# A change to a kernel

A Trainium2 kernel in Tile. Each change is traced through the code before it is run; then its result is given, and at the end why.

## The inputs

From the reference program:

~~~python
D_MODEL = 1024
BATCH = 1
SEQ = 512
DEPTH = 2
MEM_LEN = 256
D_FF = 2816
CONV_CH = 256
CONV_W = 31
SC_CH = 256
SC_W = 3
N_HEADS = 8
HEAD_DIM = 64
ATT_W = N_HEADS * HEAD_DIM
IDX_HEADS = 4
IDX_DIM = 64
TOPK_MAX = 256
Q_BLOCK = 128
ROPE_THETA = 10000.0
XA_HEADS = 4
XA_DIM = D_MODEL // XA_HEADS
MIX_W = CONV_CH + SC_CH + ATT_W
SPLIT_SIZES = (CONV_CH, CONV_CH,
               SC_CH, SC_CH, SC_CH,
               ATT_W, ATT_W, ATT_W,
               IDX_HEADS * IDX_DIM, IDX_DIM, IDX_HEADS)
N_IN = sum(SPLIT_SIZES)
SPLIT_POINTS = tuple(int(v) for v in np.cumsum(SPLIT_SIZES)[:-1])
IDX_SCALE = (IDX_HEADS ** -0.5) * (IDX_DIM ** -0.5)
RET_HEADS = 4
RET_QK_DIM = 64
RET_V_DIM = 128
RET_CHUNK = 128
DIFF_HEADS = 4
DIFF_HEAD_DIM = 64
DIFF_V_DIM = 2 * DIFF_HEAD_DIM
FFN_HIDDEN = ((int(math.ceil(8 * D_MODEL / 3)) + 255) // 256) * 256
NORM_EPS = 1e-6
RET_Q_W = RET_HEADS * RET_QK_DIM
RET_V_W = RET_HEADS * RET_V_DIM
DIFF_V_W = DIFF_HEADS * DIFF_V_DIM
def setup_inputs(seed=0):
    out = dict(first_inputs(seed))
    for name, value in second_inputs(seed + 1).items():
        if name != "x":
            out[name + "_2"] = value
    return out
def setup_inputs(seed=0):
    import zlib
    import numpy as np
    out = dict(_drawn_inputs(seed))
    spreads = {}
    factors = {'ffn1_norm': 3.291,
     'conf_ln_g': 4.903,
     'conf_ln_b': 4.841,
     'xa_norm': 8.0,
     'mem_norm': 8.0,
     'ffn2_norm': 5.337,
     'final_norm': 3.314,
     'ret_norm_2': 17.005,
     'diff_norm_2': 12.894,
     'ffn_norm_2': 2.979,
     'final_norm_2': 8.119}
    for name, (base, spread) in spreads.items():
        noise = np.random.default_rng([zlib.crc32(name.encode()), seed]).standard_normal(out[name].shape)
        drawn = base * np.exp(spread * noise) if base else spread * noise
        out[name] = __import__('jax').numpy.asarray(drawn.astype(out[name].dtype))
    for name, factor in factors.items():
        out[name] = (out[name] * factor).astype(out[name].dtype)
    return out
~~~

## The kernel

This version passes the check below. Parts that the changes do not touch are left out, as marked.

~~~python
import math
import os
from contextlib import ExitStack
import numpy as np
import concourse.bass as bass
from concourse import mybir
F32 = mybir.dt.float32
F32R = mybir.dt.float32r
I32 = mybir.dt.int32
AF = mybir.ActivationFunctionType
ALU = mybir.AluOpType
AX = mybir.AxisListType
P = 128
T = 512
D = 1024
KT = 8
F = 2816
FT = 22
MEM = 256
NB = 4
EPS = 1e-6
LN_EPS = 1e-5
NEG = -1.0e30
TAKEN = -3.0e38
TOPK = 128
PARTS = ((0, 12), (12, 10))
CHUNK = 1024
NA, NC, NRAW, NHL = 18, 26, 3, 3
def cut(K, N, kc, nc_, k_parts=None):
    out = []
    for k0, kn in k_parts or ((0, K // P),):
        for c0 in range(0, N, nc_):
            cn = min(nc_, N - c0)
            for k in range(k0, k0 + kn, kc):
                out.append((k, min(kc, k0 + kn - k), c0, cn))
    return out
def pack(W, pieces):
    return np.concatenate([
        W[k * P:(k + n) * P, c0:c0 + cn].reshape(n, P, cn).transpose(1, 0, 2).reshape(-1)
        for k, n, c0, cn in pieces])
GU_CUT = cut(D, 2 * F, 4, 256)
DN_CUT = cut(F, D, 4, 256, PARTS)
SQ_CUT = cut(D, D, 4, 256)
IDX_CUT = cut(D, 324, 2, 324)
TOK_CUT = cut(D, 512, 2, 512)
CONV_CUT = cut(D, 1280, 4, 256)
MK_CUT = SQ_CUT
MV_CUT = cut(D, D, 2, 512)
# ... lines 49 to 54 stand in the diff
    for k, kn, c0, cn in cuts:
        gs.setdefault(c0, []).append((at, k, kn, cn))
        at += P * kn * cn
    gs = list(gs.items())
    return [gs[:lead]] + [[g] for g in gs[lead:]]
def plan():
    def ffn(gu, dn):
        return [q for i in range(len(PARTS)) for q in ((gu, *GU_PART[i], 1), (dn, *DN_PART[i], 1))]
    out = []
    for l in range(2):
        out += ffn(f"ffn1_gu{l}", f"ffn1_down{l}")
        out += [(f"w_idx{l}", IDX_CUT, 0, 1), (f"w_k{l}", TOK_CUT, 0, 1), (f"w_q{l}", TOK_CUT, 0, 1), (f"w_v{l}", TOK_CUT, 0, 1),
                (f"w_conv{l}", CONV_CUT, 0, 1), (f"xa_wk{l}", MK_CUT, 0, 1), (f"xa_wv{l}", MV_CUT, 0, 1),
                (f"w_out{l}", SQ_CUT, 0, 2), (f"xa_wq{l}", SQ_CUT, 0, 1), (f"xa_wo{l}", SQ_CUT, 0, 2)]
# ... lines 69 to 75 stand in the diff
class Rows:
    def __init__(self, net, s, n, w=T, dt=F32R):
        self.per = 2 * T // w
        self.w = w
        self.tiles = [None] * ((n + self.per - 1) // self.per)
        self.net, self.s, self.dt = net, s, dt
    def slot(self, i):
        if self.tiles[i] is None:
            self.tiles[i] = self.net.C(self.s, [P, self.per, self.w], self.dt)
        return self.tiles[i]
    def __call__(self, j):
        return self.slot(j // self.per)[:, j % self.per]
class Two:
    def __init__(self, net, s, n, w=T):
        self.hi, self.lo = Rows(net, s + "h", n, w), Rows(net, s + "l", n, w)
class Norm:
    def __init__(self, net, g, first=None):
        self.net, self.g, self.first = net, g, first
        self.x = Two(net, "x", KT)
        self.S = self.S1 = None
    def feed(self, js):
        net, nc = self.net, self.net.nc
        for j in js:
            net.split(net.X[:, j], self.x.hi(j), self.x.lo(j), scale=self.g(j))
        for j in js:
            if self.S is None:
                self.S = net.A("S")
                nc.scalar.activation(out=self.S, in_=net.X[:, j], func=AF.Square)
            else:
                q = net.A("sq")
                nc.scalar.activation(out=q, in_=net.X[:, j], func=AF.Square)
                nc.vector.tensor_tensor(out=self.S, in0=self.S, in1=q, op=ALU.add)
            if self.first is not None:
                if self.S1 is None:
                    self.S1 = net.A("S1")
                    nc.scalar.activation(out=self.S1, in_=net.X[:, j], func=AF.Square, scale=self.first(j))
                else:
                    q = net.A("sq")
                    nc.scalar.activation(out=q, in_=net.X[:, j], func=AF.Square, scale=self.first(j))
                    nc.vector.tensor_tensor(out=self.S1, in0=self.S1, in1=q, op=ALU.add)
    def stats(self):
        net, nc = self.net, self.net.nc
        yield 3.0
        self.rcol = net.pool.tile([P, NB], F32, name=net.name("rcol"), tag="rcol", bufs=3)
        pc = net.columns(self.S)
        if self.first is None:
            net.rsqrt(pc, D, NB, self.rcol)
        else:
            pc1 = net.columns(self.S1)
            r1 = net.pool.tile([P, NB], F32, name=net.name("rcol"), tag="rcol", bufs=3)
            net.rsqrt(pc, D, NB, r1)
            v = net.small("v1", NB)
            nc.vector.tensor_tensor(out=v, in0=pc1, in1=r1, op=ALU.mult)
            nc.vector.tensor_tensor(out=v, in0=v, in1=r1, op=ALU.mult)
            net.rsqrt(v, D, NB, self.rcol)
            nc.vector.tensor_tensor(out=self.rcol, in0=self.rcol, in1=r1, op=ALU.mult)
# ... lines 132 to 134 left out
            for j in range(KT):
                x = net.X[:, j]
                nc.vector.scalar_tensor_tensor(out=x, in0=x, scalar=self.first(j), in1=RB1, op0=ALU.mult, op1=ALU.mult)
        yield 2.0
        self.RB = net.pool.tile([P, T], F32, name=net.name("RB"), tag="RB", bufs=1)
        net.spread(self.rcol, self.RB)
    def start(self):
        self.gen = self.net.spawn(self.stats())
    def ready(self):
        self.net.finish(self.gen)
        return self.rcol, self.RB
class Net:
    def __init__(self, ctx, tc, h):
        self.tc, self.nc, self.h = tc, tc.nc, h
        self.pool = ctx.enter_context(tc.tile_pool(name="sb", bufs=1))
        self.psum = ctx.enter_context(tc.tile_pool(name="ps", bufs=8, space=bass.MemoryType.PSUM))
# ... lines 151 to 153 left out
        self.todo = [(name, ps[i][0], ps[i][2], ps[i][3]) for name, cuts, at, lead in plan() for now in turns_of(cuts, at, lead)
                     for i in range(len(now[0][1])) for _, ps in now]
        self.ahead = []
    def name(self, s):
        self.n += 1
        return f"{s}_{self.n}"
    def const(self, shape, s, dt=F32):
        return self.pool.tile(shape, dt, name=s, tag=s, bufs=1)
    def A(self, s="a", shape=(P, T), dt=F32):
        return self.pool.tile(list(shape), dt, name=self.name(s), tag="A", bufs=NA)
    def C(self, s, shape, dt=F32R):
        return self.pool.tile(list(shape), dt, name=self.name(s), tag="C", bufs=NC)
    def small(self, s, n, bufs=24):
        return self.pool.tile([P, n], F32, name=self.name(s), tag="small", bufs=bufs)
    def bank(self, s="ps"):
        return self.psum.tile([P, T], F32, name=self.name(s), tag="ps", bufs=8)
    def spawn(self, gen, at=0.0):
        e = [gen, self.clk + at]
        self.bg.append(e)
        return e
# ... lines 174 to 179 left out
    def resume(self, e):
        try:
            e[1] = max(e[1], self.clk) + next(e[0])
        except StopIteration:
            self.bg = [x for x in self.bg if x is not e]
    def finish(self, e):
        while any(x is e for x in self.bg):
            n = min(self.bg, key=lambda x: x[1])
            self.clk = max(self.clk, n[1])
            self.resume(n)
    def flush(self):
        while self.bg:
            self.finish(self.bg[0])
    def mm(self, out, l, r, start, stop):
        self.nc.tensor.matmul(out, l, r, start=start, stop=stop)
        n = 1
        for d in r.shape[1:]:
            n *= d
        self.clk += max(0.107 if l.shape[-1] > 64 else 0.056, n / 2400.0) + 0.0025
    def mm3(self, out, lh, ll, rh, rl, start, stop):
# ... lines 200 to 205 stand in the diff
    def fetch(self, name, at, kn, cn):
        nc = self.nc
        sz = kn * cn
        raw = self.pool.tile([P, CHUNK], F32, name=self.name("wr"), tag="wraw", bufs=NRAW)
        src = self.h[name][at:at + P * sz].rearrange("(p s) -> p s", p=P)
        nc.sync.dma_start(raw[:, :sz], src)
        hi = self.pool.tile([P, CHUNK], F32R, name=self.name("wh"), tag="whi", bufs=NHL)
        lo = self.pool.tile([P, CHUNK], F32R, name=self.name("wl"), tag="wlo", bufs=NHL)
        nc.scalar.copy(hi[:, :sz], raw[:, :sz])
        eng = nc.gpsimd if name.startswith(LO_NAMES) else nc.vector
        eng.tensor_tensor(out=lo[:, :sz], in0=raw[:, :sz], in1=hi[:, :sz].bitcast(F32), op=ALU.subtract)
        v = "p (k c) -> p k c"
        return hi[:, :sz].rearrange(v, k=kn), lo[:, :sz].rearrange(v, k=kn)
    def look(self, n):
        while len(self.ahead) <= n and self.todo:
            p = self.todo.pop(0)
            self.ahead.append((p[:2], self.fetch(*p)))
    def piece(self, name, at):
        self.look(AHEAD)
        key, parts = self.ahead.pop(0)
        assert key == (name, at), (key, name, at)
        return parts
    def gemm_t(self, name, cuts, x, evac, n=T, at=0, lead=1, gate=None):
        for now in turns_of(cuts, at, lead):
            banks = [[self.bank() for _ in range(ps[0][3] // P)] for _, ps in now]
            for i in range(len(now[0][1])):
                if gate is not None:
                    gate(i)
                for (c0, ps), bk in zip(now, banks):
                    off, k0, kn, cn = ps[i]
                    wh, wl = self.piece(name, off)
                    for kk in range(kn):
                        k = k0 + kk
                        for t, b in enumerate(bk):
                            s = slice(t * P, (t + 1) * P)
                            self.mm3(b[:, :n], wh[:, kk, s], wl[:, kk, s], x.hi(k), x.lo(k),
                                     i == 0 and kk == 0, i == len(ps) - 1 and kk == kn - 1)
                        self.tick()
# ... lines 244 to 251 stand in the diff
                for kk in range(kn):
                    k = k0 + kk
                    for b in range(nblk):
                        s = slice(b * P, (b + 1) * P)
                        self.mm3(banks[b][:, :cn], x.hi(k)[:, s], x.lo(k)[:, s], wh[:, kk], wl[:, kk],
                                 i == 0 and kk == 0, i == len(ps) - 1 and kk == kn - 1)
                    self.tick()
            evac(c0, banks)
    def split(self, src, hi, lo, scale=None):
        nc = self.nc
        if scale is None:
            nc.scalar.copy(hi, src)
            nc.vector.tensor_tensor(out=lo, in0=src, in1=hi.bitcast(F32), op=ALU.subtract)
        else:
            nc.scalar.activation(out=hi, in_=src, func=AF.Copy, scale=scale)
            nc.vector.scalar_tensor_tensor(out=lo, in0=src, scalar=scale, in1=hi.bitcast(F32), op0=ALU.mult, op1=ALU.subtract)
    def rsqrt(self, src, n, w, out):
# ... lines 269 to 271 left out
        nc.scalar.activation(out=s, in_=src, func=AF.Sqrt, scale=1.0 / n, bias=self.eps)
        nc.vector.tensor_scalar(out=v, in0=src, scalar1=1.0 / n, scalar2=EPS, op0=ALU.mult, op1=ALU.add)
# ... lines 274 to 278 left out
        nc.vector.tensor_scalar(out=t, in0=t, scalar1=-0.5, scalar2=1.5, op0=ALU.mult, op1=ALU.add)
        nc.vector.tensor_tensor(out=out, in0=y, in1=t, op=ALU.mult)
    def columns(self, S):
        nb = S.shape[-1] // P
        pc = self.bank("pc")
# ... lines 284 to 287 left out
    def spread(self, rcol, out, nb=NB):
        pr = self.bank("pr")
        for b in range(nb):
            self.turn(pr[:, b * P:(b + 1) * P], rcol[:, b:b + 1].to_broadcast([P, P]))
        self.nc.scalar.copy(out, pr[:, :nb * P])
# ... lines 293 to 295 left out
    def add_x(self, norm, scale=None, last=True):
        def evac(c, banks):
            nc = self.nc
            for i, ps in enumerate(banks):
                x = self.X[:, c + i]
                if scale is None:
                    nc.vector.tensor_tensor(out=x, in0=ps, in1=x, op=ALU.add)
                else:
                    nc.vector.scalar_tensor_tensor(out=x, in0=ps, scalar=scale, in1=x, op0=ALU.mult, op1=ALU.add)
            if last and norm is not None:
                norm.feed([c, c + 1])
                if c == KT - 2:
                    norm.start()
        return evac
    def ffn(self, norm, nxt, wgu, wdn, scale):
        nc = self.nc
        for part, (f0, fn) in enumerate(PARTS):
            H = Two(self, "H", fn)
            def evac(c, banks, f0=f0, H=H):
                _, RB = norm.ready()
                f = c // 2 - f0
                g = self.A("g")
                nc.vector.tensor_tensor(out=g, in0=banks[0], in1=RB, op=ALU.mult)
                nc.scalar.activation(out=g, in_=g, func=AF.Silu)
                u = self.A("u")
                nc.vector.tensor_tensor(out=u, in0=banks[1], in1=RB, op=ALU.mult)
                nc.vector.tensor_tensor(out=u, in0=u, in1=g, op=ALU.mult)
                self.split(u, H.hi(f), H.lo(f))
            cuts, at = GU_PART[part]
            self.gemm_t(wgu, cuts, norm.x, evac, at=at)
            cuts, at = DN_PART[part]
            self.gemm_t(wdn, cuts, H, self.add_x(nxt, None if scale == 1.0 else scale, part == len(PARTS) - 1), at=at)
    def rope_tables(self):
        nc = self.nc
        pos = self.const([P, NB], "pos", I32)
        nc.sync.dma_start(pos, self.h["positions"])
        posf = self.small("posf", NB)
# ... lines 333 to 335 left out
        ang = self.A("ang", [P, NB, 32])
        for b in range(NB):
            nc.vector.tensor_scalar(out=ang[:, b], in0=inv, scalar1=posf[:, b:b + 1], scalar2=None, op0=ALU.mult)
        k = self.A("k", [P, NB, 32])
        M = 12582912.0
        nc.vector.tensor_scalar(out=k, in0=ang, scalar1=1.0 / (2 * math.pi), scalar2=M, op0=ALU.mult, op1=ALU.add)
# ... lines 342 to 361 left out
    def rope(self, src, b, nh, rcol, extra=0):
# ... lines 363 to 377 left out
        ps = self.bank("pt")
# ... lines 379 to 385 left out
    def mixer(self, l, norm, nxt):
# ... lines 387 to 390 left out
        K, Q = Two(self, "k", 4), Two(self, "q", 4)
        V = Two(self, "v", 4)
        masks = [self.causal[:, 384:]]
        works = []
        done = {}
        def index(rows):
# ... lines 397 to 401 left out
            for b in range(1, NB):
                nk = (b + 1) * P
                w = self.pool.tile([P, nk], F32, name=self.name("work"), tag=f"work{b}", bufs=1)
                qs = slice(b * P, (b + 1) * P)
# ... lines 406 to 429 left out
        def evac_idx(_, banks):
            rcol, _ = norm.ready()
# ... lines 432 to 443 left out
        def taker(dst, s):
            def evac(_, banks):
# ... lines 446 to 450 left out
        def evac_v(_, banks):
            for b, ps in enumerate(banks):
                self.split(ps, V.hi(b), V.lo(b), scale=norm.rcol[:, b:b + 1])
            self.finish(done["q"])
            done["v"] = True
        M, Y = Two(self, "m", 4), Two(self, "y", 4)
        done["Y"] = Y
        st = {}
# ... lines 459 to 512 left out
        def evac_conv(c, banks):
            RB = norm.RB
# ... lines 515 to 543 left out
        def gate(i):
            self.finish(done["dsa"] if i == 0 else done["conv"])
        class Both:
            hi = staticmethod(lambda k: Y.hi(k) if k < 4 else M.hi(k - 4))
            lo = staticmethod(lambda k: Y.lo(k) if k < 4 else M.lo(k - 4))
        self.gemm_t(f"w_out{l}", SQ_CUT, Both, self.add_x(nxt), lead=2, gate=gate)
    def dsa(self, Q, K, V, masks, Y):
# ... lines 551 to 553 left out
        def score(hd, b, e, at, sums):
            nk = (b + 1) * P
            s = slice(64 * (hd % 2), 64 * (hd % 2) + 64)
            qs = slice(b * P, (b + 1) * P)
# ... lines 558 to 567 left out
        def scores(hd):
            st = state[hd] = {}
# ... lines 570 to 577 left out
        def turns(hd):
            st = state[hd]
            st["big"] = [self.C("pt", [P, 4, 2, P]) for _ in range(2)]
            st["small"] = [self.A("pu", [P, 3 * P], F32R) for _ in range(2)]
            for b in (3, 2):
                pt = self.bank("ptr")
                for i in range(b + 1):
                    self.turn(pt[:, i * P:(i + 1) * P], st[b][:, i * P:(i + 1) * P])
                self.split(pt[:, :(b + 1) * P].rearrange("p (k c) -> p k c", c=P), st["big"][0][:, :b + 1, b - 2], st["big"][1][:, :b + 1, b - 2])
                yield 0
            pt = self.bank("ptr")
            for i in range(3):
                self.turn(pt[:, i * P:(i + 1) * P], st[1][:, i * P:(i + 1) * P])
            self.split(pt[:, :3 * P], *st["small"])
            yield 0
        def values(hd):
            st = state.pop(hd)
            pair = hd // 2
            if hd % 2:
                state["po", pair] = self.bank("po")
                rows, d = slice(0, P), slice(P * pair, P * pair + P)
            else:
                rows, d = slice(0, 64), slice(P * pair, P * pair + 64)
            po = state["po", pair]
            bh, bl = st["big"]
            sh, sl = st["small"]
            for kb in range(2):
                self.mm3(po[rows, kb * P:256], V.hi(kb)[:, d], V.lo(kb)[:, d], sh[:, 2 * P * kb:256 + P * kb], sl[:, 2 * P * kb:256 + P * kb], kb == 0, kb == 1)
            for kb in range(4):
                j = 0 if kb < 3 else 1
                r = [t[:, kb, j:].rearrange("p j c -> p (j c)") for t in (bh, bl)]
                self.mm3(po[rows, 256 + j * P:], V.hi(kb)[:, d], V.lo(kb)[:, d], r[0], r[1], kb == 0, kb == 3)
            if hd % 2 == 0:
                po = state.pop(("po", pair))
                self.split(po, Y.hi(pair), Y.lo(pair))
# ... lines 613 to 624 left out
    def memory_rows(self):
        raw = Rows(self, "mraw", KT, MEM, F32)
# ... lines 627 to 629 left out
    def memory_stats(self):
        nc = self.nc
        raw = self.memory_rows()
# ... lines 633 to 645 left out
    def memory_norm(self, l, G):
        nc = self.nc
        raw = self.memory_rows()
# ... lines 649 to 656 left out
    def memory(self, l, G):
        K = Two(self, "mk", KT, MEM)
        V = Two(self, "mv", 2, D)
        def evac_k(c, banks):
            for i, ps in enumerate(banks):
                self.split(ps[:, :MEM], K.hi(c + i), K.lo(c + i))
        def evac_v(c0, banks):
            for b, ps in enumerate(banks):
                self.split(ps, V.hi(b)[:, c0:c0 + T], V.lo(b)[:, c0:c0 + T])
        self.gemm_t(f"xa_wk{l}", MK_CUT, G, evac_k, n=MEM)
        self.gemm_tok(f"xa_wv{l}", MV_CUT, G, evac_v, nblk=2)
        self.memkv = K, V
    def cross(self, l, norm, nxt):
        nc = self.nc
        K, V = self.memkv
        heads = {}
        class O:
            hi = staticmethod(lambda k: heads[k // 2].hi(k % 2))
            lo = staticmethod(lambda k: heads[k // 2].lo(k % 2))
        def head(hd, q):
            yield 2.0
            pts = []
            for half in range(2):
                ps = self.bank("pcs")
                psv = ps.rearrange("p (b m) -> p b m", m=MEM)
                for bb in range(2):
                    b = 2 * half + bb
                    qs = slice(b * P, (b + 1) * P)
                    for i in range(2):
                        self.mm3(psv[:, bb], q.hi(i)[:, qs], q.lo(i)[:, qs], K.hi(2 * hd + i), K.lo(2 * hd + i), i == 0, i == 1)
# ... lines 687 to 691 left out
                for bb in range(2):
                    nc.scalar.activation(out=ev[:, bb], in_=psv[:, bb], func=AF.Exp, bias=nm[:, bb:bb + 1], accum_out=sums[:, bb:bb + 1])
# ... lines 694 to 696 left out
                pts.append(ev)
                yield 1.5
            yield 1.5
            th, tl = [], []
            for kb in range(2):
                pt = self.bank("pct")
                for b in range(NB):
                    self.turn(pt[:, b * P:(b + 1) * P], pts[b // 2][:, b % 2, kb * P:(kb + 1) * P])
                a, c = self.A("cth", dt=F32R), self.A("ctl", dt=F32R)
                self.split(pt, a, c)
                th.append(a)
                tl.append(c)
                yield 1.0
            yield 1.0
            heads[hd] = o = Two(self, "o", 2)
            for i in range(2):
                po = self.bank("pco")
                d = slice(256 * hd + 128 * i, 256 * hd + 128 * i + 128)
                for kb in range(2):
                    self.mm3(po, V.hi(kb)[:, d], V.lo(kb)[:, d], th[kb], tl[kb], kb == 0, kb == 1)
                self.split(po, o.hi(i), o.lo(i))
                yield 0.5
        gens = {}
        def evac(c, banks):
            hd = c // 2
            _, RB = norm.ready()
            q = Two(self, "cq", 2)
            for i, ps in enumerate(banks):
                t = self.A("cqt")
                nc.vector.scalar_tensor_tensor(out=t, in0=ps, scalar=0.0625, in1=RB, op0=ALU.mult, op1=ALU.mult)
                self.split(t, q.hi(i), q.lo(i))
            gens[hd] = self.spawn(head(hd, q))
        def gate(i):
            for hd in (2 * i, 2 * i + 1):
                self.finish(gens[hd])
        self.gemm_t(f"xa_wq{l}", SQ_CUT, norm.x, evac)
        self.gemm_t(f"xa_wo{l}", SQ_CUT, O, self.add_x(nxt), lead=2, gate=gate)
    def lam(self, l):
        nc = self.nc
        v = self.A("lam", [P, 4, 64])
        nc.sync.dma_start(v, self.h["lambdas"][l:l + 1].to_broadcast([P, 4, 64]))
        d = self.small("ld", 2)
        for i in range(2):
            p = self.A("lp", [P, 64])
            nc.vector.tensor_tensor(out=p, in0=v[:, 2 * i], in1=v[:, 2 * i + 1], op=ALU.mult)
            nc.vector.tensor_reduce(out=d[:, i:i + 1], in_=p, axis=AX.X, op=ALU.add)
# ... lines 743 to 745 left out
        nc.vector.scalar_tensor_tensor(out=out, in0=d[:, 0:1], scalar=init, in1=d[:, 1:2], op0=ALU.add, op1=ALU.subtract)
# ... lines 747 to 749 left out
    def block2(self, l, norm, nxt):
        nc = self.nc
        x = norm.x
        lam, dgain = self.lam(l)
        def t_evac(two):
            def evac(c, banks):
                _, RB = norm.ready()
                for i, ps in enumerate(banks):
                    t = self.A("t2")
# ... lines 759 to 779 stand in the diff
            pt = self.bank("pf")
            for i in range(4):
                self.turn(pt[:, i * P:(i + 1) * P], o[:, i * P:(i + 1) * P])
            s = slice(b * P, (b + 1) * P)
# ... lines 784 to 796 stand in the diff
            def first(hd):
                tab = self.A("tab")
                nc.sync.dma_start(tab, self.h["decay"][hd])
# ... lines 800 to 824 stand in the diff
                c = second(hd - 1) if hd else iter(())
                for _ in range(4):
                    for g in (a, c):
                        for d in g:
                            yield d
                            break
            while "gate" not in done:
                yield 1.0
            done["fin"] = []
            for b in range(NB):
# ... lines 835 to 874 stand in the diff
                rs = self.small("rs", 2)
                nc.vector.reciprocal(out=rs, in_=sums)
                c1 = self.small("c1", 1)
                nc.vector.tensor_scalar(out=c1, in0=rs[:, 1:2], scalar1=lam, scalar2=-1.0, op0=ALU.mult, op1=ALU.mult)
                nc.scalar.activation(out=es[0][:, :nk], in_=es[0][:, :nk], func=AF.Copy, scale=rs[:, 0:1])
                nc.vector.scalar_tensor_tensor(out=es[0][:, :nk], in0=es[1][:, :nk], scalar=c1, in1=es[0][:, :nk], op0=ALU.mult, op1=ALU.add)
                st[b, hd] = es[0]
            def turns(b, hd):
                e = st[b, hd]
                pt = self.bank("ptr")
                for i in range(b + 1):
                    self.turn(pt[:, i * P:(i + 1) * P], e[:, i * P:(i + 1) * P])
                th, tl = self.A("th", dt=F32R), self.A("tl", dt=F32R)
                self.split(pt[:, :(b + 1) * P], th[:, :(b + 1) * P], tl[:, :(b + 1) * P])
# ... lines 889 to 918 stand in the diff
        n2 = Norm(self, self.gain("ffn_norm_2", l))
        cuts, at = WO2_PART[1]
        self.gemm_t(f"w_out_2{l}", cuts, Fd, self.add_x(n2), at=at)
        self.ffn(n2, nxt, f"w_gu_2{l}", f"w_down_2{l}", 1.0)
    def last(self):
        nc = self.nc
        g = self.gain("final_norm_2")
        rcol = self.small("rl", NB)
        self.rsqrt(self.columns(self.fin.S), D, NB, rcol)
        RB = self.A("RBl")
        self.spread(rcol, RB)
# ... lines 930 to 933 left out
    def run(self, stop=99):
        nc = self.nc
        self.X = self.const([P, KT, T], "X")
# ... lines 937 to 953 left out
        def later():
            yield 40.0
            self.causal = self.const([P, T], "causal")
# ... lines 957 to 962 left out
        self.spawn(later())
# ... lines 964 to 971 left out
        for i, (nm, l) in enumerate(names):
            if i + 1 < len(names):
                todo.append((nm, l, lambda: Norm(self, G(*names[i + 1]))))
        def mid():
# ... lines 976 to 979 left out
            return Norm(self, lambda j: t[:, j:j + 1], first=g1)
        norm = n0
        for i, (nm, l) in enumerate(names):
# ... lines 983 to 985 left out
            if nm == "ffn1_norm":
                self.ffn(norm, nxt, f"ffn1_gu{l}", f"ffn1_down{l}", 0.5)
            elif nm == "mix_norm":
                self.mixer(l, norm, nxt)
            elif nm == "xa_norm":
                self.cross(l, norm, nxt)
            else:
                self.ffn(norm, nxt, f"ffn2_gu{l}", f"ffn2_down{l}", 0.5)
            norm = nxt
            if i + 1 == stop:
                break
        else:
            nxt = Norm(self, G("attn_norm_2", 1))
            self.block2(0, norm, nxt if stop > 10 else None)
            if stop > 10:
                self.fin = Fin(self)
                self.block2(1, nxt, self.fin)
# ... lines 1003 to 1007 left out
class Fin(Norm):
    def __init__(self, net):
        self.net, self.S = net, None
    def feed(self, js):
        net, nc = self.net, self.net.nc
        for j in js:
            q = net.A("sq")
            nc.scalar.activation(out=q, in_=net.X[:, j], func=AF.Square)
            if self.S is None:
                self.S = q
            else:
                nc.vector.tensor_tensor(out=self.S, in0=self.S, in1=q, op=ALU.add)
    def start(self):
        pass
TOPK_STEP = 1.1
TAP_STEP = 0.8
# ... lines 1024 to 1032 stand in the diff
GAINS += [("final_norm", 0), ("final_norm_2", 0)]
def tables():
    q = np.arange(P)[:, None]
    c = np.arange(T)[None, :] - 384
    dist = (q - c).astype(np.float64)
    causal = np.where(dist >= 0, 0.0, NEG).astype(np.float32)
    alibi = np.stack([np.where(dist >= 0, -8.0 * 2.0 ** (-2 * (h + 1)) * dist, NEG) for h in range(4)], axis=1).astype(np.float32)
    gam = np.float32(1.0) - np.exp2(np.float32(-5.0) - np.arange(4, dtype=np.float32))
    rel = np.arange(T)[None, :] - np.arange(P)[:, None]
    decay = np.stack([np.where(rel >= 0, 0.125 * float(g) ** np.maximum(rel, 0), 0.0) for g in gam]).astype(np.float32)
    inv = np.float64(10000.0) ** (-np.arange(0, 64, 2, dtype=np.float64) / 64)
    inv = np.broadcast_to(inv.astype(np.float32), (P, 32)).copy()
    return dict(causal=causal, alibi=alibi, decay=decay, inv_freq=inv, ident=np.eye(P, dtype=np.float32))
def layout(a):
    out = {}
    def feat(v):
        return np.ascontiguousarray(v.reshape(v.shape[0] // P, P).T)
    def xt(v):
        return np.ascontiguousarray(v.T.reshape(KT, P, v.shape[0]).transpose(1, 0, 2))
    out["x"] = xt(a["x"][0])
    out["mem"] = xt(a["mem"][0])
    out["positions"] = np.ascontiguousarray(a["positions"][0].reshape(NB, P).T)
    out["gains"] = np.concatenate([feat(a[n][l] if a[n].ndim == 2 else a[n]) for n, l in GAINS], axis=1)
    out["head_gains"] = np.ascontiguousarray(np.concatenate([a["ret_norm_2"], a["diff_norm_2"]]).T)
    out["lambdas"] = np.ascontiguousarray(np.stack([a[f"lambda_{n}_2"] for n in ("q1", "k1", "q2", "k2")], axis=1))
    conv = np.zeros((2, P, 2, 40), np.float32)
    for l in range(2):
        for i in range(2):
            s = slice(i * P, (i + 1) * P)
            conv[l, :, i, :31] = a["conf_dw"][l][:, s].T
# ... lines 1063 to 1065 left out
            conv[l, :, i, 34:37] = a["sc_dw"][l][:, s].T
    out["conv"] = conv
    def pairs(g, u):
        return np.stack([g.reshape(D, FT, P), u.reshape(D, FT, P)], axis=2).reshape(D, 2 * F)
    for l in range(2):
        for n in ("ffn1", "ffn2"):
            out[f"{n}_gu{l}"] = pack(pairs(a[f"{n}_w_gate"][l], a[f"{n}_w_up"][l]), GU_CUT)
            out[f"{n}_down{l}"] = pack(a[f"{n}_w_down"][l], DN_CUT)
        w = a["w_in"][l]
        av, ag, bg, cg, bh, q, k, v, qi, ki, wi = np.split(w, np.cumsum([256, 256, 256, 256, 256, 512, 512, 512, 256, 64]), axis=1)
        out[f"w_idx{l}"] = pack(np.concatenate([qi, ki, wi], axis=1), IDX_CUT)
        out[f"w_q{l}"] = pack(q, TOK_CUT)
        out[f"w_k{l}"] = pack(k, TOK_CUT)
        out[f"w_v{l}"] = pack(v, TOK_CUT)
        out[f"w_conv{l}"] = pack(np.concatenate([ag, av, cg, bh, bg], axis=1), CONV_CUT)
        wo = a["w_out"][l]
        out[f"w_out{l}"] = pack(np.concatenate([wo[512:], wo[:512]]), SQ_CUT)
        out[f"xa_wq{l}"] = pack(a["xa_wq"][l], SQ_CUT)
        out[f"xa_wk{l}"] = pack(a["xa_wkv"][l][:, :D], MK_CUT)
        out[f"xa_wv{l}"] = pack(a["xa_wkv"][l][:, D:], MV_CUT)
        out[f"xa_wo{l}"] = pack(a["xa_wo"][l], SQ_CUT)
# ... lines 1087 to 1093 stand in the diff
        wo = a["w_out_2"][l]
        out[f"w_out_2{l}"] = np.concatenate([pack(wo[i:i + 512], WO2_PART[0][0]) for i in (0, 512)])
        out[f"w_gu_2{l}"] = pack(pairs(a["w_gate_2"][l], a["w_up_2"][l]), GU_CUT)
        out[f"w_down_2{l}"] = pack(a["w_down_2"][l], DN_CUT)
    out.update(tables())
    return out
def build(arrays, stop=99):
    import concourse.bacc as _bacc
# ... lines 1102 to 1104 left out
    for name, v in arrays.items():
        h[name] = nc.dram_tensor("in_" + name, v.shape, mybir.dt.from_np(v.dtype), kind="ExternalInput").ap()
    h["out"] = nc.dram_tensor("out_t", [P, KT, T], F32, kind="ExternalOutput").ap()
# ... lines 1108 to 1110 left out
def kernel(**inputs):
    from concourse.bass_utils import run_bass_kernel_spmd as _run
    arrays = layout({n: np.ascontiguousarray(v) for n, v in inputs.items()})
    nc = build(arrays)
    r = _run(nc, [{"in_" + n: v for n, v in arrays.items()}], core_ids=[0])
    o = r.results[0]["out_t"]
    return np.ascontiguousarray(o.transpose(2, 1, 0).reshape(1, T, D))
~~~

## The check

Each version is built for the chip and then run in the instruction-level simulator with its race detector on. The run must end, and the outputs must be finite and agree with the reference within bounds. A version can fail by a data race, a semaphore race, a deadlock, NaN or inf, wrong values, a read of memory that it has not written, or a refusal by the build. The simulator fills memory that was never written with NaN and refuses most reads of bytes that still belong to an earlier tile. Tile gives a tile its slot at its first write; tiles of one tag take their slots in the order in which the code first writes them, while other ready work may be reordered; a deadlock over slots is found when the kernel is built. The race detector takes semaphore waits and drains, with what follows from them, as order. Queue order serves between TensorE's matmuls and transposes, except in the row-tile case below; on another engine it does not order a compute instruction's write after an earlier compute instruction's read, whatever the distance. It also counts as data races, when nothing orders them, two engines on one PSUM bank and 32-partition quadrant, reads included; two matmuls from different row tiles of one tiling mode into one bank and quadrant; and two Pool instructions in which different Q7 cores both read or both write the same 16 partitions, the cores being counted from each operand's start partition. A wait on an engine's compute instruction covers its earlier compute instructions. Most reads of SBUF or PSUM bytes last written under another tensor's name are refused, padding included.

## Change 1, to the kernel above

~~~diff
--- before.py
+++ after.py
@@ -49,6 +49,7 @@
 RQK_CUT = cut(D, 512, 4, 256)
 GU_PART = [([c for c in GU_CUT if f0 * 256 <= c[2] < (f0 + fn) * 256], f0 * D * 256) for f0, fn in PARTS]
 DN_PART = [([(k - f0, kn, c0, cn) for k, kn, c0, cn in DN_CUT if f0 <= k < f0 + fn], f0 * P * D) for f0, fn in PARTS]
+HALVES = [(RQK_CUT[2 * i:2 * i + 2], 256 * D * i) for i in range(2)]
 WO2_PART = [(cut(512, D, 4, 256), 0), (cut(512, D, 4, 256), 512 * D)]
 def turns_of(cuts, at=0, lead=1):
     gs = {}
@@ -69,7 +70,7 @@
         out += ffn(f"ffn2_gu{l}", f"ffn2_down{l}")
     for l in range(2):
         out += [(f"w2_rqk{l}", RQK_CUT, 0, 1), (f"w2_rv{l}", TOK_CUT, 0, 1), (f"w2_rg{l}", TOK_CUT, 0, 1),
-                (f"w2_dq{l}", RQK_CUT, 0, 1), (f"w2_dk{l}", RQK_CUT, 0, 1), (f"w2_dv{l}", TOK_CUT, 0, 1),
+                *((f"w2_{s}{l}", *q, 1) for q in HALVES for s in ("dv", "dk", "dq")),
                 *((f"w_out_2{l}", *q, 1) for q in WO2_PART)]
         out += ffn(f"w_gu_2{l}", f"w_down_2{l}")
     return out
@@ -200,6 +201,10 @@
         self.mm(out, lh, rh, start, False)
         self.mm(out, lh, rl, False, False)
         self.mm(out, ll, rh, False, stop)
+    def mm3s(self, ps):
+        for i, (x, y) in enumerate(((0, 0), (0, 1), (1, 0))):
+            for out, *lr in ps:
+                self.mm(out, lr[x], lr[2 + y], i == 0, i == 2)
     def turn(self, out, src):
         self.nc.tensor.transpose(out, src, self.ident)
         self.clk += 0.109
@@ -244,8 +249,8 @@
             gate = None
             for (c0, ps), bk in zip(now, banks):
                 evac(c0 // P, bk)
-    def gemm_tok(self, name, cuts, x, evac, nblk=NB):
-        for (c0, ps), in turns_of(cuts):
+    def gemm_tok(self, name, cuts, x, evac, nblk=NB, at=0):
+        for (c0, ps), in turns_of(cuts, at):
             banks = [self.bank() for _ in range(nblk)]
             for i, (off, k0, kn, cn) in enumerate(ps):
                 wh, wl = self.piece(name, off)
@@ -759,21 +764,24 @@
                     nc.vector.tensor_tensor(out=t, in0=ps, in1=RB, op=ALU.mult)
                     self.split(t, two.hi(c + i), two.lo(c + i))
             return evac
-        def v_evac(two):
+        def v_evac(vs, nh):
             def evac(_, banks):
                 for b, ps in enumerate(banks):
-                    self.split(ps, two.hi(b), two.lo(b), scale=norm.rcol[:, b:b + 1])
+                    if vs[b] is None:
+                        vs[b] = self.C("vv", [P, 4, 2, P]) if nh == 4 else (self.C("vv", [P, 2, 2, 2, P]) if b % 2 == 0 else None)
+                    t = vs[b] if nh == 4 else vs[b - b % 2][:, b % 2]
+                    self.split(ps[:, :nh * P].rearrange("p (h d) -> p h d", d=P), t[:, :, 0], t[:, :, 1], scale=norm.rcol[:, b:b + 1])
             return evac
-        def finish(po, gain_col, two, b, gate=None):
+        def finish(raw, gain_col, two, b, gate=None):
             ss = self.small("ss", 4)
             junk = self.A("junk", [P, P])
             for hd in range(4):
-                nc.scalar.activation(out=junk, in_=po[:, hd * P:(hd + 1) * P], func=AF.Square, accum_out=ss[:, hd:hd + 1])
+                nc.scalar.activation(out=junk, in_=raw[:, hd * P:(hd + 1) * P], func=AF.Square, accum_out=ss[:, hd:hd + 1])
             r = self.small("r", 4)
             self.rsqrt(ss, 128, 4, r)
             o = self.A("o")
             v = "p (h d) -> p h d"
-            nc.vector.tensor_tensor(out=o.rearrange(v, d=P), in0=po.rearrange(v, d=P), in1=r.unsqueeze(2).to_broadcast([P, 4, P]), op=ALU.mult)
+            nc.vector.tensor_tensor(out=o.rearrange(v, d=P), in0=raw.rearrange(v, d=P), in1=r.unsqueeze(2).to_broadcast([P, 4, P]), op=ALU.mult)
             if gate is not None:
                 nc.vector.tensor_tensor(out=o, in0=o, in1=gate, op=ALU.mult)
             yield 4.0
@@ -784,13 +792,17 @@
             v = pt.rearrange(v, d=P)
             for i in range(2):
                 self.split(v[:, 2 * i:2 * i + 2], two.hi.slot(i)[:, :, s], two.lo.slot(i)[:, :, s], scale=gain_col)
-        QK, U = Two(self, "rqk", 4), Two(self, "rv", 4)
+        QK, U = Two(self, "rqk", 4), [None] * NB
         gate = Rows(self, "gate", 4, T, F32)
         O, Fd = Two(self, "ro", 4), Two(self, "do", 4)
         done = {}
+        def weigh(out, th, tl, v, start, stop):
+            self.mm(out, th, v, start, False)
+            self.mm(out[:, 0], tl, v[:, 0], False, stop)
         def g_evac(_, banks):
             for b, ps in enumerate(banks):
                 nc.scalar.activation(out=gate(b), in_=ps, func=AF.Silu, scale=norm.rcol[:, b:b + 1])
+            done["gate"] = True
         def ret():
             raws = Rows(self, "raw", NB, T, F32)
             ths = {}
@@ -800,25 +812,27 @@
                 s = slice(64 * (hd % 2), 64 * (hd % 2) + 64)
                 for kb in range(NB):
                     nq = T - kb * P
-                    ps = self.bank("prs")
+                    ps = self.bank("prs")[:, :nq]
                     ks = slice(kb * P, (kb + 1) * P)
-                    self.mm3(ps[:, :nq], QK.hi(2 + hd // 2)[s, ks], QK.lo(2 + hd // 2)[s, ks], QK.hi(hd // 2)[s, kb * P:], QK.lo(hd // 2)[s, kb * P:], True, True)
+                    self.mm3(ps, QK.hi(2 + hd // 2)[s, ks], QK.lo(2 + hd // 2)[s, ks], QK.hi(hd // 2)[s, kb * P:], QK.lo(hd // 2)[s, kb * P:], True, True)
                     e = self.A("re")
-                    nc.vector.tensor_tensor(out=e[:, :nq], in0=ps[:, :nq], in1=tab[:, :nq], op=ALU.mult)
+                    nc.vector.tensor_tensor(out=e[:, :nq], in0=ps, in1=tab[:, :nq], op=ALU.mult)
                     th, tl = self.A("rth", dt=F32R), self.A("rtl", dt=F32R)
                     self.split(e[:, :nq], th[:, :nq], tl[:, :nq])
                     ths[hd, kb] = th, tl
                     yield RET_STEP
             def second(hd):
-                po = self.bank("pro")
-                d = slice(P * hd, P * hd + P)
                 for b in range(NB):
-                    o = po[:, b * P:(b + 1) * P]
+                    if b % 2 == 0:
+                        po = self.bank("pro").rearrange("p (b t d) -> p b t d", t=2, d=P)
                     for kb in range(b + 1):
                         ks = slice((b - kb) * P, (b - kb + 1) * P)
                         th, tl = ths[hd, kb]
-                        self.mm3(o, th[:, ks], tl[:, ks], U.hi(kb)[:, d], U.lo(kb)[:, d], kb == 0, kb == b)
-                    nc.scalar.copy(raws(b)[:, d], o)
+                        weigh(po[:, b % 2], th[:, ks], tl[:, ks], U[kb][:, hd], kb == 0, kb == b)
+                    if b % 2:
+                        o = raws.slot(b // 2)[:, :, P * hd:P * hd + P]
+                        nc.scalar.copy(o, po[:, :, 0])
+                        nc.vector.tensor_tensor(out=o, in0=po[:, :, 1], in1=o, op=ALU.add)
                     yield RET_STEP / 2
             for hd in range(5):
                 a = first(hd) if hd < 4 else iter(())
@@ -835,40 +849,29 @@
                 done["fin"].append(self.spawn(finish(raws(b), self.hg[:, l:l + 1], O, b, gate=gate(b))))
                 yield 1.5
         self.gemm_t(f"w2_rqk{l}", RQK_CUT, x, t_evac(QK))
-        self.gemm_tok(f"w2_rv{l}", TOK_CUT, x, v_evac(U))
+        self.gemm_tok(f"w2_rv{l}", TOK_CUT, x, v_evac(U, 4))
         done["ret"] = self.spawn(ret(), 2.0)
         self.gemm_tok(f"w2_rg{l}", TOK_CUT, x, g_evac)
-        done["gate"] = True
-        Q, K, V = Two(self, "dq", 4), Two(self, "dk", 4), Two(self, "dv", 4)
-        self.gemm_t(f"w2_dq{l}", RQK_CUT, x, t_evac(Q))
-        def evac_k(c, banks):
-            self.finish(done["ret"])
-            t_evac(K)(c, banks)
-        self.gemm_t(f"w2_dk{l}", RQK_CUT, x, evac_k)
-        for e in done["fin"]:
-            self.finish(e)
+        Q, K = Two(self, "dq", 4), Two(self, "dk", 4)
+        V = [[None] * NB, [None] * NB]
         tabs = Rows(self, "tabs", 4, T, F32)
-        def evac_v(c0, banks):
-            v_evac(V)(c0, banks)
-            for i in range(2):
-                nc.sync.dma_start(tabs.slot(i), self.h["alibi"][:, 2 * i:2 * i + 2])
-        self.gemm_tok(f"w2_dv{l}", TOK_CUT, x, evac_v)
-        def diff():
-            items = [(b, hd) for b in DIFF_ORDER for hd in range(4)]
+        draw = Rows(self, "draw", NB, T, F32)
+        fin = []
+        def diff(pair):
+            items = [(b, hd) for b in DIFF_ORDER for hd in (2 * pair, 2 * pair + 1)]
             st = {}
-            fin = []
             def scores(b, hd):
                 nk = (b + 1) * P
                 qs = slice(b * P, (b + 1) * P)
                 sums = self.small("sums", 2)
                 es = []
-                for j in range(2):
-                    s = slice(64 * j, 64 * j + 64)
-                    ps = self.bank("psc")
-                    self.mm3(ps[:, :nk], Q.hi(hd)[s, qs], Q.lo(hd)[s, qs], K.hi(hd)[s, :nk], K.lo(hd)[s, :nk], True, True)
+                pss = [self.bank("psc")[:, :nk] for _ in range(2)]
+                self.mm3s([(pss[j], Q.hi(hd)[s, qs], Q.lo(hd)[s, qs], K.hi(hd)[s, :nk], K.lo(hd)[s, :nk])
+                           for j, s in enumerate((slice(0, 64), slice(64, P)))])
+                for j, ps in enumerate(pss):
                     e = self.A("e")
                     nmax = self.small("nm", 1)
-                    nc.vector.tensor_tensor_reduce(out=e[:, :nk], in0=ps[:, :nk], in1=tabs(hd)[:, T - nk:], scale=-0.125, scalar=3.0e38,
+                    nc.vector.tensor_tensor_reduce(out=e[:, :nk], in0=ps, in1=tabs(hd)[:, T - nk:], scale=-0.125, scalar=3.0e38,
                                                    op0=ALU.add, op1=ALU.min, accum_out=nmax)
                     nc.scalar.activation(out=e[:, :nk], in_=e[:, :nk], func=AF.Exp, scale=-1.0, bias=nmax, accum_out=sums[:, j:j + 1])
                     es.append(e)
@@ -889,30 +892,50 @@
                 st[b, hd] = th, tl
             def values(b, hd):
                 th, tl = st.pop((b, hd))
-                if hd == 0:
-                    st["po", b] = self.bank("po")
+                j = hd % 2
+                if j == 0:
+                    st["po", b] = self.bank("po").rearrange("p (h t d) -> p h t d", t=2, d=P)
                 po = st["po", b]
-                d = slice(P * hd, P * hd + P)
                 for kb in range(b + 1):
                     ks = slice(kb * P, (kb + 1) * P)
-                    self.mm3(po[:, d], th[:, ks], tl[:, ks], V.hi(kb)[:, d], V.lo(kb)[:, d], kb == 0, kb == b)
-                if hd == 3:
-                    fin.append(self.spawn(finish(st.pop(("po", b)), dgain, Fd, b), 0.5))
+                    weigh(po[:, j], th[:, ks], tl[:, ks], V[pair][kb - kb % 2][:, kb % 2, j], kb == 0, kb == b)
+                if j:
+                    po = st.pop(("po", b))
+                    o = draw(b)[:, 256 * pair:256 * pair + 256].rearrange("p (h d) -> p h d", d=P)
+                    nc.scalar.copy(o, po[:, :, 0])
+                    nc.vector.tensor_tensor(out=o, in0=po[:, :, 1], in1=o, op=ALU.add)
+                    if pair:
+                        fin.append(self.spawn(finish(draw(b), dgain, Fd, b), 0.5))
             n = len(items)
-            for i in range(n + 4):
+            lag = DIFF_LAG
+            for i in range(n + 2 * lag):
                 if i < n:
                     scores(*items[i])
-                    yield DIFF_STEP
-                if 0 <= i - 2 < n:
-                    turns(*items[i - 2])
-                    yield DIFF_STEP
-                if 0 <= i - 4 < n:
-                    values(*items[i - 4])
-                    yield DIFF_STEP
+                    yield DIFF_STEP[pair]
+                if 0 <= i - lag < n:
+                    turns(*items[i - lag])
+                    yield DIFF_STEP[pair]
+                if 0 <= i - 2 * lag < n:
+                    values(*items[i - 2 * lag])
+                    yield DIFF_STEP[pair]
             for e in fin:
                 while any(e is z for z in self.bg):
                     yield 0.5
-        done["diff"] = self.spawn(diff(), 1.0)
+        for pair, (cuts, at) in enumerate(HALVES):
+            self.gemm_tok(f"w2_dv{l}", cuts, x, v_evac(V[pair], 2), at=at)
+            if pair == 0:
+                self.finish(done["ret"])
+            def evac_q(c, banks):
+                if pair:
+                    self.finish(done["diff"])
+                t_evac(Q)(c, banks)
+                nc.sync.dma_start(tabs.slot(pair), self.h["alibi"][:, 2 * pair:2 * pair + 2])
+            self.gemm_t(f"w2_dk{l}", cuts, x, t_evac(K), at=at)
+            if pair == 0:
+                for e in done["fin"]:
+                    self.finish(e)
+            self.gemm_t(f"w2_dq{l}", cuts, x, evac_q, at=at)
+            done["diff"] = self.spawn(diff(pair), 1.0)
         cuts, at = WO2_PART[0]
         self.gemm_t(f"w_out_2{l}", cuts, O, self.add_x(None, last=False), at=at)
         self.finish(done["diff"])
@@ -1024,9 +1047,10 @@
 TAPS = 26
 TAP_WAIT = True
 DSA_STEP = 1.2
-DIFF_STEP = 0.8
+DIFF_STEP = (1.5, 0.5)
+DIFF_LAG = 2
 DIFF_ORDER = (3, 2, 1, 0)
-RET_STEP = 2.0
+RET_STEP = 1.0
 LO_NAMES = ("w_k", "w_q", "w_v", "w_conv", "xa_wk", "xa_wv")
 AHEAD = 2
 GAINS = [(n, l) for n in ("ffn1_norm", "mix_norm", "xa_norm", "mem_norm", "ffn2_norm", "attn_norm_2", "ffn_norm_2") for l in range(2)]
@@ -1087,7 +1111,7 @@
         rq, rk, rv, rg, dq, dk, dv = np.split(a["w_in_2"][l], np.cumsum([256, 256, 512, 512, 512, 512]), axis=1)
         out[f"w2_dq{l}"] = pack(dq, RQK_CUT)
         out[f"w2_dk{l}"] = pack(dk, RQK_CUT)
-        out[f"w2_dv{l}"] = pack(dv, TOK_CUT)
+        out[f"w2_dv{l}"] = pack(dv, RQK_CUT)
         out[f"w2_rqk{l}"] = pack(np.concatenate([rq, rk], axis=1), RQK_CUT)
         out[f"w2_rv{l}"] = pack(rv, TOK_CUT)
         out[f"w2_rg{l}"] = pack(rg, TOK_CUT)
~~~

### Trace

1. Hunks in order.
 - `HALVES` is new: the two column halves of `RQK_CUT`, with DRAM offsets.
 - `plan` streams `dv`, `dk`, `dq` per half.
 - `mm3s` is new: it interleaves products over several outputs.
 - `gemm_tok` gains `at`.
 - `v_evac` writes C tiles that hold hi and lo side by side.
 - `finish` reads SBUF rows for both callers.
 - `U` becomes a list; `weigh` is new; `done["gate"]` moves into `g_evac`.
 - `first` slices its bank early; `second` uses one bank per two query blocks and sums two column groups into `raws`.
 - `diff` runs per pair, with `draw`, `tabs` per pair and a new bank layout.
 - Step constants change; `dv` is packed with `RQK_CUT`.

2. Does the weight stream match its consumers? `cut(D, 512, 4, 256)` gives (0,4,0,256), (4,4,0,256), (0,4,256,256), (4,4,256,256). Each piece has 128·4·256 = 131072 elements, so half 1 begins at 262144 = `256 * D * 1`. `turns_of(cuts, at)` starts its counter there, so both the plan and `gemm_tok` use keys 262144 and 393216. Plan order dv0, dk0, dq0, dv1, dk1, dq1 equals the order of the calls, and `assert key == (name, at)` holds. A piece is 1024 elements per partition, equal to `CHUNK`. `dv` is packed with the same cut.

3. Shapes in `v_evac`. For `nh == 4` the tile is [P,4,2,P] = 1024 words, one C slot of 4 KiB. For `nh == 2`, b=0 allocates [P,2,2,2,P], b=1 leaves `vs[1]` None and uses `vs[0][:, 1]`, b=2 allocates again, b=3 uses `vs[2][:, 1]`. `t[:, :, 0]` and `t[:, :, 1]` are [P,nh,P], matching the source `ps[:, :nh * P]`; the gemm wrote 256 columns and nh·P is 256, so no unwritten PSUM is read. The DVE instruction has one PSUM tensor, `src`, and the tile as SBUF input. Every word of the tile is written before use.

4. Does `weigh` accumulate correctly? `out` is [P,2,P], 256 columns of one bank. At b=1, kb=0 writes both column groups with start, then `tl` times `v[:, 0]` adds to group 0 without start. At kb=1 all bits of those columns are set, so both add. Group 0 holds th·hi + tl·hi and group 1 th·lo; their sum is the three-term product.

5. In `second`, b=1's start clears the bits of the whole bank, b=0's columns included. Does that lose b=0? The Trainium skill's PSUM page states that `first_mm` clears bits and not data, and that unwritten bytes stay readable. b=0's group is complete by then, and nothing adds to it later. In `diff`, j=1 starts after `values` for j=0 has issued all its kb, so the same holds. The stop flag missing on group 1 has no observable effect on hardware by that page. Closed.

6. Reading back: `nc.scalar.copy(o, po[:, :, 0])`, then DVE `out=o, in0=po[:, :, 1], in1=o`. Both touch one bank. The DVE read needs `o` from the copy, so Tile orders it after ACT; the copy waits for the last matmul. No two engines are in the bank at once. In `second`, `raws.slot(b // 2)[:, :, 128*hd:...]` maps rows 0,1 to b-1,b: correct for b=1 and b=3.

7. `mm3s`: Q and K slices 0:64 and 64:128 are two row tiles. Could two row tiles share a bank and quadrant? `pss` holds two separate `bank("psc")` tiles, both live through all six matmuls, so they are different banks. Index check: `lr` = Qhi, Qlo, Khi, Klo; the pairs are Qhi·Khi, Qhi·Klo, Qlo·Khi; start is i=0 and stop i=2 per output. A bank's next holder waits for the DVE reader of its previous one, which itself followed the matmuls, so reuse across row tiles is ordered by more than queue order.

8. PSUM slots. During `dv` half 1 with `diff(0)` running: 4 gemm banks + 1 `po` kept between j=0 and j=1 + 2 `psc` = 7. During `rg`: 4 + 1 `pro` + 1 `prs` = 6. In `evac_q` of pair 1, 2 gemm banks are held while `diff(0)` finishes: 2+1+2 = 5. Eight suffice.

9. C slots, NC = 26. x 8, QK 4, U 4, gate 2, raws 2 = 20; `V[0]` adds 2 = 22; O's 4 would give 26 even with QK and U still counted. After `self.finish(done["ret"])` QK and U have had their last access; K half 0 makes at most 20. With gate and raws gone: x 8, O 4, V0 2, K0 2, Q0 2, tabs 1 = 19. `draw` 2, V1 2, K1 2 reach 25. Then `diff(0)` is finished before Q1 and `tabs.slot(1)`: V0, K0, Q0 and tabs0 (7) drop out, 18 + 3 = 21. Fd's 4 make 25, with x already releasable after `dq` half 1. No first write lacks a slot.

10. A slots, NA = 18. In `ret`, the fourth step of `first(hd)` has 8 tiles of hd-1, 6 of hd, the tab and `e` = 16; then `th` and `tl`, with the tab's last read issued, make 17. In `diff`, at `turns(i-2)`: three `es[0]`, four old th/tl, two new = 9; even four `o` and a junk give 14. `t2` is transient. No deadlock arises.

11. Is any generator waiting on something never set? `ret` waits for `"gate" in done`, set by `g_evac` once all four rows are traced; `finish(done["ret"])` comes after `rg`. `done["fin"]` is filled by `ret`, and its entries are finished after `ret`. `evac_q` for pair 0 skips the finish; for pair 1 `done["diff"]` is `diff(0)`, whose `fin` is empty. `diff(pair)` takes its pair by argument; `evac_q` reads the loop variable only within its own iteration.

12. Who writes each moved read? `tabs(hd)` for hd in (2·pair, 2·pair+1) is `tabs.slot(pair)`, loaded by that pair's `evac_q` before the spawn. `draw(b)` columns 0:256 come from `diff(0)`, completed before Q1 is written; 256:512 come from `diff(1)` just before `finish` is spawned. K and Q rows 2·pair and 2·pair+1 are written by `t_evac` with c = 0 or 2. `V[pair][kb - kb % 2][:, kb % 2, j]` is the half's head j. All are covered.

13. Weighing: no printed line leaves an access unordered or a slot unobtainable. The riskiest new access is the pair of accumulation groups sharing a bank under `weigh`; it closes because each group completes before the next start and start clears only bits. The remaining risk lies in slot counts near their limits (25 of 26, 17 of 18). The forecast is a pass.

Verdict before the run: it passes the check (chance of passing: 87 in 100).

### Result

The version passed the check.

## Why change 1 passed

A near version deadlocked:

~~~text
DeadlockException: Deadlock detected!
Tile re_3170_17871 (needed by I-17872, InstTensorTensor from kernel.py::824) is waiting for a slot of tag 'A' of pool 'sb' (bufs=18); all of that tag's slots are held by rth_3129_17709, rth_3132_17715, rth_3137_17741, rth_3140_17747, rth_3148_17779, rth_3151_17785, rth_3156_17811, rth_3159_17817, rtl_3130_17710, rtl_3133_17716, rtl_3138_17742, rtl_3141_17748, rtl_3149_17780, rtl_3152_17786, rtl_3157_17812, rtl_3160_17818, tab_3164_17839, tab_3165_17841.
[cut]
~~~

From that version to this one:

~~~diff
--- before.py
+++ after.py
@@ -807,43 +807,36 @@
             raws = Rows(self, "raw", NB, T, F32)
             ths = {}
-            def first(i):
-                tabs = []
-                for hd in (2 * i, 2 * i + 1):
-                    tab = self.A("tab")
-                    nc.sync.dma_start(tab, self.h["decay"][hd])
-                    tabs.append(tab)
+            def first(hd):
+                tab = self.A("tab")
+                nc.sync.dma_start(tab, self.h["decay"][hd])
+                s = slice(64 * (hd % 2), 64 * (hd % 2) + 64)
                 for kb in range(NB):
                     nq = T - kb * P
+                    ps = self.bank("prs")[:, :nq]
                     ks = slice(kb * P, (kb + 1) * P)
-                    pss = [self.bank("prs")[:, :nq] for _ in range(2)]
-                    self.mm3s([(pss[j], QK.hi(2 + i)[s, ks], QK.lo(2 + i)[s, ks], QK.hi(i)[s, kb * P:], QK.lo(i)[s, kb * P:])
-                               for j, s in enumerate((slice(0, 64), slice(64, P)))])
+                    self.mm3(ps, QK.hi(2 + hd // 2)[s, ks], QK.lo(2 + hd // 2)[s, ks], QK.hi(hd // 2)[s, kb * P:], QK.lo(hd // 2)[s, kb * P:], True, True)
+                    e = self.A("re")
+                    nc.vector.tensor_tensor(out=e[:, :nq], in0=ps, in1=tab[:, :nq], op=ALU.mult)
+                    th, tl = self.A("rth", dt=F32R), self.A("rtl", dt=F32R)
+                    self.split(e[:, :nq], th[:, :nq], tl[:, :nq])
+                    ths[hd, kb] = th, tl
+                    yield RET_STEP
+            def second(hd):
+                for b in range(NB):
+                    if b % 2 == 0:
+                        po = self.bank("pro").rearrange("p (b t d) -> p b t d", t=2, d=P)
+                    for kb in range(b + 1):
+                        ks = slice((b - kb) * P, (b - kb + 1) * P)
+                        th, tl = ths[hd, kb]
+                        weigh(po[:, b % 2], th[:, ks], tl[:, ks], U[kb][:, hd], kb == 0, kb == b)
+                    if b % 2:
+                        o = raws.slot(b // 2)[:, :, P * hd:P * hd + P]
+                        nc.scalar.copy(o, po[:, :, 0])
+                        nc.vector.tensor_tensor(out=o, in0=po[:, :, 1], in1=o, op=ALU.add)
                     yield RET_STEP / 2
-                    for j, ps in enumerate(pss):
-                        e = self.A("re")
-                        nc.vector.tensor_tensor(out=e[:, :nq], in0=ps, in1=tabs[j][:, :nq], op=ALU.mult)
-                        th, tl = self.A("rth", dt=F32R), self.A("rtl", dt=F32R)
-                        self.split(e[:, :nq], th[:, :nq], tl[:, :nq])
-                        ths[2 * i + j, kb] = th, tl
-                    yield RET_STEP
-            def second(i):
-                for b in range(NB):
-                    po = self.bank("pro").rearrange("p (h t d) -> p h t d", t=2, d=P)
-                    for j in range(2):
-                        hd = 2 * i + j
-                        for kb in range(b + 1):
-                            ks = slice((b - kb) * P, (b - kb + 1) * P)
-                            th, tl = ths[hd, kb]
-                            weigh(po[:, j], th[:, ks], tl[:, ks], U[kb][:, hd], kb == 0, kb == b)
-                    o = raws(b)[:, 256 * i:256 * i + 256].rearrange("p (h d) -> p h d", d=P)
-                    nc.scalar.copy(o, po[:, :, 0])
-                    nc.vector.tensor_tensor(out=o, in0=po[:, :, 1], in1=o, op=ALU.add)
-                    if i == 1:
-                        done["raw", b] = True
-                    yield RET_STEP
-            for i in range(3):
-                a = first(i) if i < 2 else iter(())
-                c = second(i - 1) if i else iter(())
-                for _ in range(8):
+            for hd in range(5):
+                a = first(hd) if hd < 4 else iter(())
+                c = second(hd - 1) if hd else iter(())
+                for _ in range(4):
                     for g in (a, c):
                         for d in g:
~~~

The tightest place is tag `A` inside `ret`, where `bufs=NA` gives 18 slots. `first(hd)` is per head. At its fourth step, 8 `rth`/`rtl` tiles of head hd-1 are live, because `second(hd - 1)` at b=3 still reads all of them. With 6 tiles of hd, the `tab` and `e` that makes 16. The new `th` and `tl` give 17 if the tab's slot has come back after its last read, and 18 if it has not. After that step `second(hd - 1)` takes its b=3 step and the 8 older tiles can be released, so the next `tab` has room.

The near version ran `first(i)` per pair of heads: `for hd in (2 * i, 2 * i + 1)` loads two tabs, and `ths[2 * i + j, kb]` keeps 16 tiles for `second(i - 1)`. Its message lists eight `rth`, eight `rtl` and two `tab`, which is all 18. The next `re` comes in code order before the last reads by `second`, and in that build no slot came free.

The deciding rule comes from the message and the stated slot rule: a first write waits for a free slot of its tag, in the order written. The shared-bank groups in `weigh` hold because each group finishes before the next start, and a start clears bits only.

The trace in hindsight. The forecast was right. Step 10 decided it: 8 + 6 + 1 + 1 = 16, then 17, within 18; the near version's 16 + 2 = 18 shows the limit is real. Step 9's C counts (20, 22, 26, 20, 19, 25, 21, 25) and step 8's banks (7, 6, 5) recount correctly, as do step 2's offsets 131072, 262144 and 393216. Step 13 ranked the `weigh` groups as riskiest, yet also named 17 of 18 as remaining risk. The pass settles the doubts about slots and shared banks in the simulator; no run on a chip is shown.

To carry over. When a software-pipelined producer is regrouped from one head to two, count the tiles of its shared tag still awaited by the later stage plus those the next round writes first, against `bufs`, at the step just before the old ones have their last read.
